# A change to a kernel

A Trainium2 kernel in raw Bass. Each change is traced through the code before it is run; then its result is given, and at the end why.

## The inputs

From the reference program:

~~~python
D_MODEL = 1024
BATCH = 1
SEQ = 512
DEPTH = 1
DEC_BATCH = 8
DEC_SEQ = 1
PAST_LEN = 512
PAGE_SIZE = 128
HEAD_DIM = 64
HEADS_PER_GROUP = 4
DIL_GROUPS = ((128, 1), (512, 4), (2048, 16))
N_ATT_GROUPS = len(DIL_GROUPS)
ATT_WIDTH = N_ATT_GROUPS * HEADS_PER_GROUP * HEAD_DIM
ATT_OUT = HEADS_PER_GROUP * HEAD_DIM
QBLOCK = 128
POOL_WINDOWS = (2, 4, 8, 16)
N_POOL_GROUPS = len(POOL_WINDOWS)
POOL_WIDTH = D_MODEL // 2
POOL_GROUP = POOL_WIDTH // N_POOL_GROUPS
POOL_BUF = max(POOL_WINDOWS) - 1
SSM_WIDTH = D_MODEL // 2
SSM_GROUP_CH = 16
SSM_GROUPS = SSM_WIDTH // SSM_GROUP_CH
SSM_STATE = 64
N_BRANCH = 3
IN_COLS = 3 * ATT_WIDTH + POOL_WIDTH + SSM_WIDTH + N_BRANCH * D_MODEL
SPLIT_POINTS = (ATT_WIDTH, 2 * ATT_WIDTH, 3 * ATT_WIDTH,
                3 * ATT_WIDTH + POOL_WIDTH, 3 * ATT_WIDTH + POOL_WIDTH + SSM_WIDTH)
D_FF = ((8 * D_MODEL + 3 * 256 - 1) // (3 * 256)) * 256
ALPHA = (2 * DEPTH) ** 0.25
BETA = (8 * DEPTH) ** -0.25
LN_EPS = 1e-5
~~~

The reference program's inputs, by name, type and shape:

~~~text
x_prompt: float32 [1, 512, 1024]
x_sample: float32 [8, 1, 1024]
cache_k_w128: float32 [1, 8, 128, 4, 64]
cache_v_w128: float32 [1, 8, 128, 4, 64]
cache_k_w512: float32 [1, 8, 512, 4, 64]
cache_v_w512: float32 [1, 8, 512, 4, 64]
cache_k_w2048: float32 [1, 8, 512, 4, 64]
cache_v_w2048: float32 [1, 8, 512, 4, 64]
state_pool: float32 [1, 8, 15, 512]
state_ssm_re: float32 [1, 8, 32, 64]
state_ssm_im: float32 [1, 8, 32, 64]
w_in: float32 [1, 1024, 6400]
pool_w: float32 [1, 4, 128, 128]
pool_scale: float32 [1, 512]
ssm_lambda_re: float32 [1, 32, 64]
ssm_lambda_im: float32 [1, 32, 64]
ssm_b_re: float32 [1, 32, 64, 16]
ssm_b_im: float32 [1, 32, 64, 16]
ssm_c_re: float32 [1, 32, 16, 64]
ssm_c_im: float32 [1, 32, 16, 64]
ssm_d: float32 [1, 512]
ssm_log_step: float32 [1, 32]
ssm_w_glu: float32 [1, 512, 512]
w_br_att: float32 [1, 256, 1024]
w_br_pool: float32 [1, 512, 1024]
w_br_ssm: float32 [1, 512, 1024]
w_out: float32 [1, 1024, 1024]
ln1_g: float32 [1, 1024]
ln1_b: float32 [1, 1024]
ffn_w_gate: float32 [1, 1024, 2816]
ffn_w_up: float32 [1, 1024, 2816]
ffn_w_down: float32 [1, 2816, 1024]
ln2_g: float32 [1, 1024]
ln2_b: float32 [1, 1024]
~~~

## The kernel

This version passes the check below. Parts that the changes do not touch are left out, as marked.

~~~python
import math
from contextlib import ExitStack
import numpy as np
import concourse.bass as bass
from concourse import mybir
F32 = mybir.dt.float32
F32R = mybir.dt.float32r
I32 = mybir.dt.int32
ALU = mybir.AluOpType
ACT = mybir.ActivationFunctionType
AX = mybir.AxisListType
P = 128
D = 1024
SEQ, DEC = 512, 8
T = SEQ + DEC
HALF = T // 2
KD = D // P
FF = 2816
KF = FF // P
ATT = 768
N_GROUPS, HEADS, E = 3, 4, 64
# ... lines 22 to 28 left out
NT = SEQ // P
CH = 8
NC = SEQ // CH
ALPHA = 2.0 ** 0.25
EPS = 1e-5
BIG = 1e30
# ... lines 35 to 44 stand in the diff
    if PAN_POOLB <= p < PAN_QKV or PAN_GLU <= p < PAN_SSMBR:
# ... lines 46 to 53 stand in the diff
def qkv_panel(p):
    n = p - PAN_QKV
    return (n % 9) // 3, n % 3, n // 9
# ... lines 57 to 65 left out
ATT_STEPS = [(h, i) for h in range(HEADS) for i in reversed(range(NT))]
def keys_of(g, i):
    return [kt for kt in range(NT) if kt <= i and (g or kt >= i - 1)]
def quads_of(n):
    blocks = [(g, kt) for g in range(N_GROUPS) for kt in keys_of(g, ATT_STEPS[n][1])]
# ... lines 71 to 102 left out
    at = slots.index((PAN_DEC + 2, 0))
# ... lines 104 to 111 left out
def build(nc, ins, outs):
    (x_prompt, x_sample, ck128, cv128, ck512, cv512, ck2048, cv2048, state_pool, ssm_re, ssm_im, w_in, pool_w,
     pool_scale, lam_re, lam_im, b_re, b_im, c_re, c_im, ssm_d, log_step, w_glu, w_br_att, w_br_pool,
     w_br_ssm, w_out, ln1_g, ln1_b, w_gate, w_up, w_down, ln2_g, ln2_b) = ins
# ... lines 116 to 121 left out
    with ctx:
        ctx.enter_context(nc.allow_non_contiguous_dma(reason="per-feature vectors: one element per partition"))
        place = [((nc.sbuf_base + 31) // 32) * 32]
        def at(name, shape, dt, offset=None):
            size = 4 * int(np.prod(shape[1:]))
            where = place[0] if offset is None else offset
            if offset is None:
                place[0] += (size + 31) // 32 * 32
            return nc.alloc_sbuf_tensor_at(name, shape, dt, offset=where)
        def region(size):
            where = place[0]
            place[0] += (size + 31) // 32 * 32
            return where
# ... lines 135 to 142 stand in the diff
        tw = at("tw", [P, 2, T], F32)
        ident = at("ident", [P, P], F32)
        ones = at("ones", [P, P], F32)
# ... lines 146 to 152 left out
        small = at("small", [P, 64], F32)
# ... lines 154 to 157 left out
        ln1g, ln1b, ln2g, ln2b = (vecs[:, 8 * n:8 * n + 8] for n in range(4))
# ... lines 159 to 165 left out
        r1, r2, r3 = region(36 * 1024), region(18432), region(16640)
        r_u, r_y, r4 = region(8320), region(8320), region(22784)
# ... lines 168 to 211 left out
        ya_hi = at("ya_hi", [P, 2, T], F32R, r_y)
        ya_lo = at("ya_lo", [P, 2, T], F32R, r_y + 4160)
# ... lines 214 to 217 left out
        sc = at("sc", [P, 2, 1280], F32, r4)
        ptr = at("ptr", [P, 2, 512], F32, r4 + 10240)
        tdi = at("tdi", [P, 512], I32, r4)
        m_hi = at("m_hi", [P, KD, T], F32R, r1)
        m_lo = at("m_lo", [P, KD, T], F32R, r1 + 16640)
# ... lines 223 to 230 stand in the diff
        def rows(a):
            return a.rearrange("p (h t) -> p h t", h=2)
        sems = {}
        def sem(name):
            if name not in sems:
                sems[name] = ctx.enter_context(nc.semaphore(name))
            return sems[name]
        raw_full = [sem(f"raw_full{n}") for n in range(RAW)]
        hi_done, lo_done = sem("hi_done"), sem("lo_done")
        panel_done = sem("panel_done")
        drained = [sem(f"drained{n}") for n in range(4)]
# ... lines 242 to 246 left out
        v_bra, v_brp, v_brs = w_view(w_br_att), w_view(w_br_pool), w_view(w_br_ssm)
        v_gate, v_up, v_down = w_view(w_gate), w_view(w_up), w_view(w_down)
        def panel_source(p):
            if p < PAN_POOL:
                return v_in[:, :, COL_SSM + P * p:COL_SSM + P * (p + 1)]
            if p < PAN_POOLG:
                c = COL_POOL + P * (p - PAN_POOL)
                return v_in[:, :, c:c + P]
            if p < PAN_POOLB:
                c = COL_GATE + D + P * (p - PAN_POOLG)
                return v_in[:, :, c:c + P]
            if p < PAN_QKV:
                return v_brp[:, :, P * (p - PAN_POOLB):P * (p - PAN_POOLB + 1)]
            if p < PAN_GLU:
                kind, g, hc = qkv_panel(p)
                c = (0, COL_K, COL_V)[kind] + 256 * g + P * hc
                return v_in[:, :, c:c + P]
# ... lines 264 to 270 stand in the diff
            return v_brs[:, :, c:c + P] if p % 2 else v_in[:, :, COL_GATE + 2 * D + c:COL_GATE + 2 * D + c + P]
# ... lines 272 to 281 stand in the diff
                sent[name] = sent.get(name, 0) + 16
                sp.dma_start(dst, src).then_inc(sem(name), 16)
            for p in range(RAW):
                load(p, p, panel_source(p), panel_blocks(p), None)
# ... lines 286 to 295 left out
            for dst, src in loads:
                sp.dma_start(dst, src).then_inc(par_in, 16)
# ... lines 298 to 304 left out
            for dst, src in loads:
                sp.dma_start(dst, src).then_inc(vec_in, 16)
            assert len(loads) == N_VEC
            def stack(ct):
                sp.wait_ge(sem("stack_zeros"), ct + 1)
                for q in range(4):
# ... lines 311 to 315 left out
                    sp.dma_start(ust[ct][0:32, q, 1, NC:], u_ssm[r, ct, SEQ:T]).then_inc(sem(f"stacked{ct}"), 16)
            def cache_load(n):
                g, cache = n % 3, (cache_k, cache_v)[n // 3]
                keys, step = (P, DILATION[g]) if g < 2 else (PAST // DILATION[2], DILATION[2])
# ... lines 320 to 326 stand in the diff
                        sp.wait_ge(sem("state_staged"), ct + 1)
                        for n, (prompt, sample) in enumerate(((ssmre_p, ssmre_s), (ssmim_p, ssmim_s))):
                            store(prompt[0, 0].rearrange("(a g) p -> a (g p)", g=2)[4 * ct:4 * ct + 4], st_out[0:4, n, :],
# ... lines 330 to 332 left out
                    if step == "pool_old":
                        sp.wait_ge(sem("pool_staged"), 1)
                        store(pool_p[0, 0], stage_dec[0:PBUF, :], "pool_sent")
                        store(pool_s[0].rearrange("b s c -> (b s) c"), stage_dec[PBUF:PBUF + DEC, :], "pool_sent")
                    if step[0] in ("v_tokens", "k_tokens"):
                        name, hc, i = step
                        sp.wait_ge(sem(name), NT * hc + i + 1)
                        c = slice(P * hc, P * hc + P)
                        for g in range(N_GROUPS):
                            if g or i == NT - 1:
                                dst = (vp, kp)[name == "k_tokens"][g][0, 0].rearrange("t h e -> t (h e)")
# ... lines 344 to 346 left out
                if p == 10:
                    sp.wait_ge(drained[0], 2)
                    sp.wait_ge(drained[1], 2)
# ... lines 350 to 355 left out
                if p == PAN_DEC + 6:
                    sp.wait_ge(sem("o_split"), len(ATT_STEPS))
                    for n in range(5):
                        cache_load(n)
                if p == PAN_DEC + 8:
                    sp.wait_ge(sem("reps_done"), 3)
                    for g in range(N_GROUPS):
                        store(ks[g][0].rearrange("b s h e -> b (s h e)"), reps[1][0:32:4, g, :], "reps_sent")
                        store(vs[g][0].rearrange("b s h e -> b (s h e)"), reps[2][0:32:4, g, :], "reps_sent")
                if p == PAN_DEC + 10:
                    sp.wait_ge(sem("cache_scored"), 1)
                    cache_load(5)
# ... lines 368 to 373 stand in the diff
            with sp.Fori(0, KD) as i:
                k0 = 0
                for j, blocks in enumerate(DOWN_K):
# ... lines 377 to 387 stand in the diff
        def _(pool):
            count = [0]
            def link(ins):
                count[0] += 1
                ins.then_inc(sem("pool_seq"), 1)
                pool.wait_ge(sem("pool_seq"), count[0])
            def lo(slot, raw_slot, blocks, n):
                pool.wait_ge(hi_done, n + 1)
                nc.gpsimd.tensor_tensor(w_lo[:, slot, 0:blocks * P], raw[:, raw_slot, 0:blocks * P],
                                        w_hi[:, slot, 0:blocks * P].bitcast(F32), ALU.subtract).then_inc(lo_done, 1)
            nc.gpsimd.memset(ones[:, :], 1.0).then_inc(consts, 1)
# ... lines 399 to 427 left out
            for p in range(2, PAN_OUT):
                lo(p % RING, p % RAW, panel_blocks(p), p)
# ... lines 430 to 449 stand in the diff
                            ins = mm(ps[:, 2 * out_pair + h, 0:HALF], w, x[:, k0 + k, HALF * h:HALF * (h + 1)],
                                     start=(first and k == 0 and m == 0), stop=(last and k == blocks - 1 and m == 2))
                    if inner is not None:
                        if k == blocks - 1:
# ... lines 454 to 459 stand in the diff
                if p >= 2:
                    pe.wait_ge(drained[p % 2], p // 2)
                multiply(p % RING, panel_blocks(p), hi, lo, p % 2, inner=p)
            pe.wait_ge(consts, 2)
            for c in range(KD):
                if c == 0:
                    pe.wait_ge(x_in, 16 * (NT + 1))
# ... lines 467 to 641 left out
            def scores(n, g):
                h, i = ATT_STEPS[n]
                r = slice(64 * (h % 2), 64 * (h % 2) + 64)
                if n % 8 == 0 and g == 0:
                    pe.wait_ge(sem("k_tokens"), NT * (n // 8 + 1))
# ... lines 647 to 681 left out
                if name in todo:
                    todo[name](*args)
# ... lines 684 to 753 stand in the diff
            def hi(slot, raw_slot, blocks, n, turn, used=None):
                act.wait_ge(raw_full[raw_slot], turn)
                if used is not None:
                    act.wait_ge(panel_done, used)
                A(w_hi[:, slot, 0:blocks * P], raw[:, raw_slot, 0:blocks * P], ACT.Copy).then_inc(hi_done, 1)
            def hi_static(p):
                if p < PAN_END:
                    hi(p % RING, p % RAW, panel_blocks(p), p, 16 * (p // RAW + 1), p - RING + 1 if p >= RING else None)
# ... lines 762 to 766 left out
            for c in range(KD):
                act.wait_ge(sem("x_turned"), c + 1)
                A(x_hi[:, c, 0:SEQ], ps[:, 4 + c % 4, :], ACT.Copy).then_inc(sem("x_high"), 1)
            act.wait_ge(sem("x_turned"), KD + 1)
            A(x_hi[:, :, SEQ:T], ps[:, 0, 0:DEC * KD].rearrange("p (c b) -> p c b", b=DEC), ACT.Copy).then_inc(sem("x_high"), 1)
# ... lines 772 to 776 left out
            def evacuate(p):
                if p >= PAN_ATTB or PAN_POOLB <= p < PAN_QKV:
                    return
                act.wait_ge(panel_done, p + 1)
                b = 2 * (p % 2)
                if p < PAN_POOL:
# ... lines 783 to 787 left out
                    A(u_ssm[:, p, SEQ:T], ps[:, b + 1, 252:260], ACT.Copy).then_inc(drained[p % 2], 1)
                elif p < PAN_POOLG:
                    A(rows(upool[:, p - PAN_POOL, 16:16 + T]), pair(p % 2), ACT.Copy).then_inc(drained[p % 2], 1)
                elif p < PAN_POOLB:
                    A(rows(z[:, p - PAN_POOLG, :]), pair(p % 2), ACT.Tanh, scale=0.5).then_inc(drained[p % 2], 1)
                elif p >= PAN_ATTG:
# ... lines 794 to 797 left out
                    A(rows(tga[:, p - PAN_ATTG, :]), pair(p % 2), ACT.Tanh, scale=0.5).then_inc(drained[p % 2], 1)
# ... lines 799 to 805 left out
                elif p < PAN_GLU:
# ... lines 807 to 812 left out
                    dst = (q_t[:, hc, g, :], k_t[:, hc, g, :], v_t[:, g, :])[kind]
# ... lines 814 to 883 left out
            def decode_softmax():
                act.wait_ge(sem("s32_done"), 1)
                A(sc32[:, 0:291], sc32[:, 0:291], ACT.Exp, bias=small[0:32, 1:2], scale=0.125,
                  accum_out=small[0:32, 2:3]).then_inc(sem("e32_done"), 1)
                act.wait_ge(sem("p_turned"), 1)
                A(pt32[:, 0:2, :], ps[:, 5, 0:64].rearrange("p (g c) -> p g c", g=2), ACT.Copy)
                A(pt32[0:32, 2, :], ps[0:32, 5, 64:96], ACT.Copy).then_inc(sem("p_copied"), 1)
# ... lines 891 to 896 left out
            def exp(n):
                act.wait_ge(sem("max_done"), n + 1)
                cols = P * sum(len(quad) for quad in quads_of(n))
                A(sc[:, n % 2, 0:cols], sc[:, n % 2, 0:cols], ACT.Exp, bias=small[:, 8 + n % 2:9 + n % 2], scale=0.125,
                  accum_out=small[:, 10 + n % 2:11 + n % 2]).then_inc(sem("exp_done"), 1)
            def probs(n, m):
# ... lines 903 to 905 left out
                if m < len(quads):
# ... lines 907 to 910 left out
                    A(ptr[:, turned % 2, 0:P * k], ps[:, 7, 0:P * k], ACT.Copy).then_inc(sem("pt_copied"), 1)
                else:
                    act.wait_ge(sem("pt_used"), turned)
                    r = slice(64 * (h % 2), 64 * (h % 2) + 64)
                    A(ya_hi[r, h // 2, P * i:P * i + P], ps[r, 6, 0:P], ACT.Copy).then_inc(sem("o_high"), 1)
# ... lines 916 to 927 left out
            for p in range(PAN_OUT):
                hi_static(p + LOOK)
                for k in range(panel_blocks(p)):
                    for step in INNER.get((p, k), []):
# ... lines 932 to 964 stand in the diff
                        q = PAN_FF + j + LOOK
                        hi(q % RING, q % RAW, 8, None, i * 32 + 16 * (q // RAW + 1), i * 4 + (q - RING + 1))
                    else:
                        hi_static(looks + j + LOOK)
                    act.wait_ge(panel_done, i * 4 + (PAN_FF + j + 1))
# ... lines 970 to 995 stand in the diff
            count = [0]
            told = {}
            def link(ins):
                count[0] += 1
                ins.then_inc(sem("dve_seq"), 1)
                dve.wait_ge(sem("dve_seq"), count[0])
            def tell(ins, name):
                told[name] = told.get(name, 0) + 1
                ins.then_inc(sem(name), 1)
                dve.wait_ge(sem(name), told[name])
# ... lines 1006 to 1026 left out
            def turn_params():
# ... lines 1028 to 1030 left out
                for n in range(2):
                    src = ps[:, 5 + n, :].rearrange("p (a g h) -> p a g h", g=2, h=16)
# ... lines 1033 to 1045 left out
            def params():
# ... lines 1047 to 1050 left out
                def stt(out, a, s, b, o1, o2):
                    link(V.scalar_tensor_tensor(v(out), v(a), s, v(b), o1, o2))
# ... lines 1053 to 1226 left out
            def pool_diff():
                dve.wait_ge(sem("pool_turned"), 1)
                for g, w in enumerate(POOL_W):
                    src = upool[:, g, 0:16 + SEQ]
                    n, size = 1, SEQ + 16
                    bufs = wide
                    cur, turn = src, 0
                    while n < w:
                        out = bufs[turn]
                        link(V.tensor_tensor(out[:, 2 * n - 1:size], cur[:, 2 * n - 1:size], cur[:, n - 1:size - n], ALU.add))
                        cur, turn, n = out, 1 - turn, 2 * n
# ... lines 1238 to 1316 left out
            def bias():
# ... lines 1318 to 1352 left out
            def branch(p):
                dve.wait_ge(panel_done, p + 1)
                if p < PAN_QKV:
                    n = p - PAN_POOLB
                    V.scalar_tensor_tensor(rows(z[:, n, :]), rows(z[:, n, :]), 1.0, pair(p % 2), ALU.add, ALU.mult
                                           ).then_inc(drained[p % 2], 1)
                elif p < PAN_ATTG:
                    n = (p - PAN_SSMBR) // 2
# ... lines 1361 to 1371 stand in the diff
                                           ALU.subtract).then_inc(sem("m_split"), 1)
            def glu(p):
                n = p - PAN_GLU
                dve.wait_ge(drained[p % 2], p // 2 + 1)
# ... lines 1376 to 1391 left out
            for step in AFTER[-1]:
                run(step)
            for p in range(PAN_OUT):
# ... lines 1395 to 1402 stand in the diff
                    run(step)
                if p == PAN_SSMBR - 1:
# ... lines 1405 to 1458 stand in the diff
        'ssm_lambda_re', 'ssm_lambda_im', 'ssm_b_re', 'ssm_b_im', 'ssm_c_re', 'ssm_c_im', 'ssm_d', 'ssm_log_step',
        'ssm_w_glu', 'w_br_att', 'w_br_pool', 'w_br_ssm', 'w_out', 'ln1_g', 'ln1_b', 'ffn_w_gate', 'ffn_w_up',
        'ffn_w_down', 'ln2_g', 'ln2_b']
_OUTS = ([(1, SEQ, D), (DEC, 1, D)] + [(1, 1, min(w, SEQ), HEADS, E) for w in WINDOWS for _ in range(2)]
# ... lines 1463 to 1469 left out
    arrays, ins, outs = {}, [], []
# ... lines 1471 to 1479 left out
~~~

## The check

Each version is built for the chip and then run in the instruction-level simulator with its race detector on. The run must end, and the outputs must be finite and agree with the reference within bounds. A version can fail by a data race, a semaphore race, a deadlock, NaN or inf, wrong values, a read of memory that it has not written, or a refusal by the build. The simulator fills memory that was never written with NaN and refuses most reads of bytes that still belong to an earlier tile.

## Change 1, to the kernel above

~~~diff
--- before.py
+++ after.py
@@ -35,10 +35,13 @@
 ROUND = 1.5 * 2.0 ** 23
 SLOPE = [[2.0 ** (-8.0 * (4 * g + h + 1) / 12) for h in range(HEADS)] for g in range(N_GROUPS)]
 PAN_SSM, PAN_POOL, PAN_POOLG, PAN_POOLB, PAN_QKV = 0, 4, 8, 16, 24
-PAN_GLU, PAN_SSMBR, PAN_ATTG, PAN_ATTB, PAN_OUT = 42, 46, 62, 70, 78
-PAN_FF, PAN_DOWN, PAN_END = 86, 130, 162
+PAN_GLU, PAN_SSMBR, PAN_ATTG, PAN_ATTB, PAN_OUT = 42, 46, 62, 70, 72
+PAN_FF, PAN_DOWN, PAN_END = 80, 124, 156
+OUT_ATTB, OUT_OUT = PAN_ATTB, PAN_ATTB + 8
+READ_FF = (OUT_OUT + 4) // 2
 DOWN_K = (6, 6, 5, 5)
 RAW, RING = 2, 4
+POOL_ADDS = (1, 3)
 SP_LAG = 8
 LOOK = 3
 def panel_blocks(p):
@@ -46,8 +49,6 @@
         return 4
     if PAN_SSMBR <= p < PAN_ATTG:
         return 8 if p % 2 == 0 else 4
-    if PAN_ATTB <= p < PAN_OUT:
-        return 2
     if p >= PAN_DOWN:
         return DOWN_K[(p - PAN_DOWN) % 4]
     return 8
@@ -135,8 +136,9 @@
         raw = at("raw", [P, RAW, 1024], F32)
         w_hi = at("w_hi", [P, RING, 1024], F32R)
         w_lo = at("w_lo", [P, RING, 1024], F32R)
-        x_hi = at("x_hi", [P, KD, T], F32R)
-        x_lo = at("x_lo", [P, KD, T], F32R)
+        r_xhi, r_xlo = region(4 * KD * T), region(4 * KD * T)
+        x_hi = at("x_hi", [P, KD, T], F32R, r_xhi)
+        x_lo = at("x_lo", [P, KD, T], F32R, r_xlo)
         r_z = region(4 * KD * T)
         z = at("z", [P, KD, T], F32, r_z)
         tg = at("tg", [P, 2, T], F32)
@@ -223,8 +225,15 @@
         assert r1 + 33280 <= r2
         f_hi = at("f_hi", [P, KF, T], F32R, r1)
         f_lo = at("f_lo", [P, KF, T], F32R, r1 + 45760)
-        ytok = [at(f"ytok{n}", [P, D], F32, r1 + 4096 * n) for n in range(2)]
-        assert r1 + 91520 <= r4 + 22784
+        (L_SHIFT, L_ACC, L_ACCQ, L_SQ, L_RSTD, L_OFF, L_MEAN) = (0, 1, 2, 3, 5, 6, 7)
+        lnr = at("lnr", [P, 8, T], F32, r2)
+        ztok = at("ztok", [P, NT, D], F32, r_xhi)
+        zdec = at("zdec", [DEC, D], F32, r_xlo)
+        gb = at("gb", [P, 2, D], F32, r1 + 91520)
+        stats = at("stats", [P, NT + 1, KD, 6], F32, r1 + 91520 + 8192)
+        mv = at("mv", [P, NT + 1, 2], F32, r1 + 91520 + 8192 + 960)
+        rn = at("rn", [P, 2, NT + 1], F32, r1 + 91520 + 8192 + 1024)
+        assert r1 + 91520 + 9280 <= r4 + 22784
         ps = ctx.enter_context(nc.psum_tensor("ps", [P, 8, 512], F32))
         def pair(n):
             return ps[:, 2 * n:2 * n + 2, 0:HALF]
@@ -264,7 +273,7 @@
             if p < PAN_SSMBR:
                 return v_glu[:, :, P * (p - PAN_GLU):P * (p - PAN_GLU + 1)]
             if p >= PAN_ATTB:
-                return v_bra[:, :, P * (p - PAN_ATTB):P * (p - PAN_ATTB + 1)]
+                return v_bra[:, :, 512 * (p - PAN_ATTB):512 * (p - PAN_ATTB + 1)]
             if p >= PAN_ATTG:
                 return v_in[:, :, COL_GATE + P * (p - PAN_ATTG):COL_GATE + P * (p - PAN_ATTG + 1)]
             c = (p - PAN_SSMBR) // 2 * P
@@ -272,10 +281,10 @@
         block = ctx.enter_context(nc.Block())
         @block.sync
         def _(sp):
-            def load(p, slot, src, blocks, wait):
+            def load(p, slot, src, blocks, wait, rows_of=None):
                 if wait is not None:
                     sp.wait_ge(lo_done, wait)
-                dst = raw[:, slot, 0:blocks * P].rearrange("p (k n) -> p k n", k=blocks)
+                dst = raw[:, slot, 0:blocks * P].rearrange("p (k n) -> p k n", k=rows_of or blocks)
                 sp.dma_start(dst, src).then_inc(raw_full[slot], 16)
             sent = {}
             def store(dst, src, name):
@@ -320,7 +329,7 @@
                 src = cache[g][0].rearrange("b (r s) h e -> r s b (h e)", s=step)[:, 0]
                 sp.dma_start(cbuf[n][0:keys, :, :], src).then_inc(sem(f"cache_in{n}"), 16)
             for p in range(RAW, PAN_OUT):
-                load(p, p % RAW, panel_source(p), panel_blocks(p), p - RAW + 1)
+                load(p, p % RAW, panel_source(p), panel_blocks(p), p - RAW + 1, 2 if p >= PAN_ATTB else None)
                 for step in AFTER.get(p - SP_LAG, []) + [x for k in range(8) for x in INNER.get((p - SP_LAG, k), [])]:
                     if step[0] == "ssm_out":
                         ct = step[1]
@@ -368,6 +377,10 @@
             with sp.Fori(0, KD // 2) as i:
                 for j in range(2):
                     load(None, j, v_out[:, :, bass.ds(i * (2 * P) + P * j, P)], 8, i * 2 + (PAN_OUT + j - RAW + 1))
+            sp.wait_ge(sem("decode_done"), 1)
+            sp.wait_ge(sem("reps_sent"), 16 * 2 * N_GROUPS)
+            for n, vec in enumerate((ln2_g, ln2_b)):
+                sp.dma_start(gb[:, n, :], vec[0].unsqueeze(0).broadcast_to([P, D])).then_inc(sem("gb_in"), 16)
             with sp.Fori(0, KF) as i:
                 for j, view in enumerate((v_gate, v_up)):
                     load(None, j, view[:, :, bass.ds(i * P, P)], 8, i * 2 + (PAN_FF + j - RAW + 1))
@@ -377,11 +390,14 @@
                     load(None, j % 2, v_down[:, k0:k0 + blocks, bass.ds(i * P, P)], blocks, i * 4 + (PAN_DOWN + j - RAW + 1))
                     k0 += blocks
             for i in range(NT + 1):
-                sp.wait_ge(sem("y_staged"), i + 1)
+                if i in POOL_ADDS:
+                    sp.wait_ge(sem("y_added_pool"), POOL_ADDS.index(i) + 1)
+                else:
+                    sp.wait_ge(sem("y_added"), len([n for n in range(i + 1) if n not in POOL_ADDS]))
                 if i < NT:
-                    store(y_p[0, P * i:P * i + P, :], ytok[i % 2][:, :], f"y_sent{i}")
+                    store(y_p[0, P * i:P * i + P, :], ztok[:, i, :], f"y_sent{i}")
                 else:
-                    store(y_s.rearrange("b s d -> (b s) d"), ytok[i % 2][0:DEC, :], f"y_sent{i}")
+                    store(y_s.rearrange("b s d -> (b s) d"), zdec[:, :], f"y_sent{i}")
             for name, value in sent.items():
                 sp.wait_ge(sem(name), value)
         @block.gpsimd
@@ -430,20 +446,33 @@
                 for step in AFTER.get(p - 4, []):
                     if step == "bias":
                         bias_tables()
-            with pool.Fori(0, (KD + 2 * KF) // 4) as i:
+            for p in range(PAN_OUT, PAN_FF + LOOK):
+                lo(p % RING, p % RAW, 8, p)
+            for c in range(KD):
+                pool.wait_ge(sem("x1_high"), c + 1)
+                nc.gpsimd.tensor_tensor(x_lo[:, c, :], z[:, c, :], x_hi[:, c, :].bitcast(F32), ALU.subtract
+                                        ).then_inc(sem("x1_split"), 1)
+            lo(LOOK % RING, LOOK % RAW, 8, PAN_FF + LOOK)
+            with pool.Fori(0, KF // 2 - 1) as i:
                 for j in range(4):
-                    lo((PAN_OUT + j) % RING, j % RAW, 8, i * 4 + (PAN_OUT + j))
+                    lo((PAN_FF + j) % RING, j % RAW, 8, i * 4 + (PAN_FF + 4 + j))
             with pool.Fori(0, KD) as i:
                 for j in range(4):
                     lo((PAN_DOWN + j) % RING, j % RAW, DOWN_K[j], i * 4 + (PAN_DOWN + j))
+            for n, t in enumerate(POOL_ADDS):
+                pool.wait_ge(sem("y_scaled"), t + 1)
+                nc.gpsimd.tensor_tensor(ztok[:, t, :], ztok[:, t, :], gb[:, 1, :], ALU.add).then_inc(sem("y_added_pool"), 1)
         @block.tensor
         def _(pe):
             mm = nc.tensor.matmul
             def tr(out, in_):
                 n = in_.partition_size()
                 return nc.tensor.transpose(out, in_, ident[0:n, 0:n])
-            def multiply(slot, blocks, hi, lo, out_pair, k0=0, first=True, last=True, inner=None):
+            def multiply(slot, blocks, hi, lo, out_pair, k0=0, first=True, last=True, inner=None,
+                         ready=None, middle=None):
                 for k in range(blocks):
+                    if ready is not None:
+                        pe.wait_ge(ready, k + 1)
                     wh, wl = (w[:, slot, P * k:P * k + P] for w in (w_hi, w_lo))
                     for m, (w, x) in enumerate(((wh, hi), (wh, lo), (wl, hi))):
                         for h in range(2):
@@ -454,6 +483,8 @@
                             ins.then_inc(panel_done, 1)
                         for step in INNER.get((inner, k), []):
                             run(step)
+                    if middle is not None and k == 4:
+                        middle()
                 return ins
             def panel(p, hi, lo, wait=True):
                 pe.wait_ge(lo_done, p + 1)
@@ -684,70 +715,91 @@
             for step in AFTER[-1]:
                 run(step)
             pe.wait_ge(sem("x_split"), KD + 1)
-            for p in range(PAN_OUT):
+            for p in range(PAN_ATTB):
                 if p == PAN_POOLB:
                     pe.wait_ge(sem("pool_split"), 4)
                 if p == PAN_GLU:
                     pe.wait_ge(sem("gelu_split_done"), 4)
                 if p == PAN_SSMBR + 1:
                     pe.wait_ge(sem("ys_split"), 4)
-                if p == PAN_ATTB:
-                    pe.wait_ge(sem("decode_done"), 1)
                 rows_of = (x_hi, x_lo)
                 if PAN_POOLB <= p < PAN_QKV:
                     rows_of = (yp_hi, yp_lo)
                 if PAN_GLU <= p < PAN_SSMBR or (PAN_SSMBR <= p < PAN_ATTG and p % 2):
                     rows_of = (ys_hi, ys_lo)
-                if PAN_ATTB <= p:
-                    rows_of = (ya_hi, ya_lo)
                 panel(p, *rows_of)
                 for step in AFTER.get(p, []):
                     run(step)
-            pe.wait_ge(sem("m_split"), KD)
-            with pe.Fori(0, KD // 4) as i:
-                for j in range(4):
-                    pe.wait_ge(lo_done, i * 4 + (PAN_OUT + j + 1))
-                    pe.wait_ge(drained[j % 2], i * 2 + (PAN_OUT + j) // 2)
-                    multiply((PAN_OUT + j) % RING, 8, m_hi, m_lo, j % 2).then_inc(panel_done, 1)
-            def norm_sums(n):
-                for c in range(KD):
-                    pe.wait_ge(sem("z_done"), KD * n + c + 1)
-                    for h in range(2):
-                        ins = mm(ps[:, 4 + h, 0:HALF], ones[:, :], z[:, c, HALF * h:HALF * (h + 1)],
-                                 start=c == 0, stop=c == KD - 1)
-                ins.then_inc(sem("sum_done"), 1)
-                for c in range(KD):
-                    pe.wait_ge(sem("squared"), KD * n + c + 1)
-                    for h in range(2):
-                        ins = mm(ps[:, 6 + h, 0:HALF], ones[:, :], tg[:, c % 2, HALF * h:HALF * (h + 1)],
-                                 start=c == 0, stop=c == KD - 1)
-                    ins.then_inc(sem("square_summed"), 1)
-            norm_sums(0)
-            pe.wait_ge(sem("x1_split"), KD)
+            pe.wait_ge(sem("decode_done"), 1)
+            for p in range(PAN_ATTB, PAN_OUT):
+                pe.wait_ge(lo_done, p + 1)
+                for o in range(4):
+                    n = OUT_ATTB + 4 * (p - PAN_ATTB) + o
+                    pe.wait_ge(drained[n % 2], n // 2)
+                    for k in range(2):
+                        wh, wl = (w[:, p % RING, 512 * k + P * o:512 * k + P * o + P] for w in (w_hi, w_lo))
+                        for m, (w, x) in enumerate(((wh, ya_hi), (wh, ya_lo), (wl, ya_hi))):
+                            for h in range(2):
+                                ins = mm(ps[:, 2 * (n % 2) + h, 0:HALF], w, x[:, k, HALF * h:HALF * (h + 1)],
+                                         start=k == 0 and m == 0, stop=k == 1 and m == 2)
+                    ins.then_inc(sem("att_out") if o < 3 else panel_done, 1)
+            def row_sum(n, row, start, stop):
+                for h in range(2):
+                    ins = mm(ps[:, 4 + 2 * n + h, 0:HALF], ones[:, :], row[:, HALF * h:HALF * (h + 1)], start=start, stop=stop)
+                return ins
+            def shift_sum():
+                pe.wait_ge(sem("four_summed"), 1)
+                row_sum(0, lnr[:, L_ACC, :], True, True).then_inc(sem("shift_formed"), 1)
+            for c in range(KD):
+                p, n = PAN_OUT + c, OUT_OUT + c
+                pe.wait_ge(lo_done, p + 1)
+                if c < 6:
+                    pe.wait_ge(drained[n % 2], n // 2)
+                else:
+                    pe.wait_ge(sem("centred"), c - 1)
+                multiply(p % RING, 8, m_hi, m_lo, n % 2, ready=sem("m_split") if c == 0 else None,
+                         middle=shift_sum if c == 4 else None).then_inc(panel_done, 1)
+            pe.wait_ge(sem("shift_read"), 1)
+            pe.wait_ge(sem("square_used"), KD - 1)
+            row_sum(0, lnr[:, L_ACC, :], True, False)
+            row_sum(1, lnr[:, L_ACCQ, :], True, False)
+            pe.wait_ge(sem("centred"), KD)
+            row_sum(0, z[:, KD - 1, :], False, True).then_inc(sem("sum_done"), 1)
+            pe.wait_ge(sem("squared"), KD)
+            row_sum(1, lnr[:, L_SQ + 1, :], False, True).then_inc(sem("square_summed"), 1)
             with pe.Fori(0, KF // 2) as i:
                 for j in range(4):
                     pe.wait_ge(lo_done, i * 4 + (PAN_FF + j + 1))
-                    pe.wait_ge(drained[j], i * 1 + (PAN_FF // 2 if j < 2 else 0))
-                    multiply((PAN_FF + j) % RING, 8, x_hi, x_lo, j).then_inc(panel_done, 1)
+                    if j < 2:
+                        pe.wait_ge(drained[j], i * 1 + READ_FF)
+                    else:
+                        pe.wait_ge(drained[j], i * 1 + 1)
+                    multiply((PAN_FF + j) % RING, 8, x_hi, x_lo, j, ready=sem("x1_split") if j == 0 else None
+                             ).then_inc(panel_done, 1)
             pe.wait_ge(sem("f_split"), KF)
-            with pe.Fori(0, KD // 2) as i:
+            def turn(o, read, free):
+                pe.wait_ge(drained[o], read)
+                pe.wait_ge(drained[2 + o], free)
+                for i in range(NT):
+                    tr(ps[:, 4 + 2 * o, P * i:P * i + P], tw[:, o, P * i:P * i + P])
+                tr(ps[0:DEC, 5 + 2 * o, 0:P], tw[:, o, SEQ:T]).then_inc(sem("z_turned"), 1)
+            def down_turn(i, first):
                 for o in range(2):
                     k0 = 0
                     for j, blocks in enumerate(DOWN_K):
                         pe.wait_ge(lo_done, i * 8 + (PAN_DOWN + 4 * o + j + 1))
                         if j == 0:
-                            pe.wait_ge(drained[o], i * 1 + (PAN_FF // 2 + KF // 2))
+                            pe.wait_ge(drained[o], i * 1 + (READ_FF + KF // 2))
                         multiply((PAN_DOWN + j) % RING, blocks, f_hi, f_lo, o, k0, j == 0, j == 3).then_inc(panel_done, 1)
                         k0 += blocks
-            norm_sums(1)
-            for i in range(NT + 1):
-                n = P if i < NT else DEC
-                if i >= 4:
-                    pe.wait_ge(sem("y_staged"), i - 3)
-                for c in range(KD):
-                    pe.wait_ge(sem("y_done"), c + 1)
-                    ins = tr(ps[0:n, 2 * (i % 4) + c // 4, P * (c % 4):P * (c % 4) + P], z[:, c, P * i:P * i + n])
-                ins.then_inc(sem("y_turned"), 1)
+                        if j == 0 and o == 1:
+                            turn(0, i * 1 + (READ_FF + KF // 2 + 1), i * 1 + (FF_READS + KF // 2))
+                        if j == 0 and o == 0 and not first:
+                            turn(1, i * 1 + (READ_FF + KF // 2), i * 1 + (FF_READS + KF // 2 - 1))
+            down_turn(0, True)
+            with pe.Fori(1, KD // 2) as i:
+                down_turn(i, False)
+            turn(1, READ_FF + KF // 2 + KD // 2, FF_READS + KF // 2 + KD // 2 - 1)
         @block.scalar
         def _(act):
             A = nc.scalar.activation
@@ -932,33 +984,43 @@
                         run(step)
                 evacuate(p)
                 if p >= PAN_ATTB:
-                    act.wait_ge(sem("m_summed"), p - PAN_ATTB + 1)
-                    A(m_hi[:, p - PAN_ATTB, :], z[:, p - PAN_ATTB, :], ACT.Copy, scale=0.5).then_inc(sem("m_high"), 1)
+                    for n in range(4 * (p - PAN_ATTB), 4 * (p - PAN_ATTB) + 4):
+                        act.wait_ge(sem("m_summed"), n + 1)
+                        A(m_hi[:, n, :], z[:, n, :], ACT.Copy, scale=0.5).then_inc(sem("m_high"), 1)
                 for step in AFTER.get(p, []):
                     run(step)
                 if p == PAN_SSMBR - 1:
                     for ct in range(4):
                         act.wait_ge(sem("glu_used"), 4)
                         high_rows(ys_hi, ct, 0.25).then_inc(sem("ys_high"), 1)
-            with act.Fori(0, KD // 4) as i:
-                for j in range(4):
-                    q = PAN_OUT + j + LOOK
-                    hi(q % RING, q % RAW, 8, None, i * 32 + 16 * (q // RAW + 1), i * 4 + (q - RING + 1))
-            def norm(n):
-                g_v, b_v = ((ln1g, ln1b), (ln2g, ln2b))[n]
-                for c in range(KD):
-                    act.wait_ge(sem("centred"), KD * n + c + 1)
-                    if c >= 2:
-                        act.wait_ge(sem("square_summed"), KD * n + c - 1)
-                    A(tg[:, c % 2, :], z[:, c, :], ACT.Square).then_inc(sem("squared"), 1)
-                act.wait_ge(sem("var_done"), n + 1)
-                A(tw[:, 1, :], tw[:, 0, :], ACT.Sqrt).then_inc(sem("std_done"), 1)
-                for c in range(KD):
-                    act.wait_ge(sem("scaled"), KD * n + c + 1)
-                    if n == 0:
-                        A(x_hi[:, c, :], z[:, c, :], ACT.Identity, bias=b_v[:, c:c + 1],
-                          scale=g_v[:, c:c + 1]).then_inc(sem("x1_high"), 1)
-            norm(0)
+            def square(c):
+                act.wait_ge(sem("centred"), c + 1)
+                if c >= 2:
+                    act.wait_ge(sem("square_used"), c - 1)
+                A(lnr[:, L_SQ + c % 2, :], z[:, c, :], ACT.Square).then_inc(sem("squared"), 1)
+            for c in range(KD):
+                hi_static(PAN_OUT + c + LOOK)
+                if c == 4:
+                    for n in range(4):
+                        square(n)
+                if c > 4:
+                    square(c - 1)
+            square(KD - 1)
+            act.wait_ge(drained[3], 1)
+            A(lnr[:, L_SQ, :], lnr[:, L_RSTD, :], ACT.Sqrt, bias=small[:, 48:49]).then_inc(sem("std_done"), 1)
+            def offset(c):
+                if c == 0:
+                    act.wait_ge(sem("offset_done"), 1)
+                else:
+                    act.wait_ge(sem("x1_full"), c - 1)
+                A(lnr[:, L_SQ + c % 2, :], lnr[:, L_OFF, :], ACT.Identity, bias=ln1b[:, c:c + 1],
+                  scale=ln1g[:, c:c + 1]).then_inc(sem("offset_row"), 1)
+            offset(0)
+            for c in range(KD):
+                if c + 1 < KD:
+                    offset(c + 1)
+                act.wait_ge(sem("x1_full"), c + 1)
+                A(x_hi[:, c, :], z[:, c, :], ACT.Copy).then_inc(sem("x1_high"), 1)
             def ff_turn(i, looks):
                 for j in range(4):
                     if looks is None:
@@ -970,26 +1032,39 @@
                     if j % 2 == 0:
                         A(rows(tg[:, j // 2, :]), pair(j), ACT.Tanh, scale=0.5).then_inc(sem("f_tanh"), 1)
                     else:
-                        act.wait_ge(drained[j], i * 1 + ((PAN_FF // 2 if j == 1 else 0) + 1))
+                        act.wait_ge(drained[j], i * 1 + ((READ_FF if j == 1 else FF_READS) + 1))
                         A(f_hi[:, bass.ds(i * 2 + j // 2, 1), :], tw[:, bass.ds(j // 2, 1), :], ACT.Copy,
                           scale=0.5).then_inc(sem("f_high"), 1)
             with act.Fori(0, KF // 2 - 1) as i:
                 ff_turn(i, None)
             ff_turn(KF // 2 - 1, PAN_DOWN - 4)
-            with act.Fori(0, KD - 1) as i:
-                for j in range(4):
-                    q = PAN_DOWN + j + LOOK
-                    hi(q % RING, q % RAW, panel_blocks(q), None, i * 32 + 16 * (q // RAW + 1), i * 4 + (q - RING + 1))
-            for j in range(4):
-                hi_static(PAN_END - 4 + j + LOOK)
-            norm(1)
-            for i in range(NT + 1):
-                n = P if i < NT else DEC
-                act.wait_ge(sem("y_turned"), i + 1)
-                if i >= 2:
-                    act.wait_ge(sem(f"y_sent{i - 2}"), 16)
-                A(ytok[i % 2][0:n, :].rearrange("p (h c) -> p h c", h=2), ps[0:n, 2 * (i % 4):2 * (i % 4) + 2, :],
-                  ACT.Copy).then_inc(sem("y_staged"), 1)
+            def to_rows(o, output):
+                act.wait_ge(sem("z_turned"), output)
+                c = bass.ds(output * P - P, P)
+                A(ztok[:, :, c], ps[:, 4 + 2 * o, :].rearrange("p (t c) -> p t c", t=NT), ACT.Copy)
+                A(zdec[:, c], ps[0:DEC, 5 + 2 * o, 0:P], ACT.Copy).then_inc(drained[2 + o], 1)
+            def down_turn(i, first, looks):
+                for j in range(8):
+                    if looks is None:
+                        q = PAN_DOWN + j + LOOK
+                        hi(q % RING, q % RAW, panel_blocks(q), None, i * 64 + 16 * (q // RAW + 1), i * 8 + (q - RING + 1))
+                    else:
+                        hi_static(looks + j + LOOK)
+                    if j == 5:
+                        to_rows(0, i * 2 + 1)
+                    if j == 1 and not first:
+                        to_rows(1, i * 2)
+            down_turn(0, True, PAN_DOWN)
+            with act.Fori(1, KD // 2 - 1) as i:
+                down_turn(i, False, None)
+            down_turn(KD // 2 - 1, False, PAN_END - 8)
+            to_rows(1, KD)
+            act.wait_ge(sem("var2_done"), 1)
+            A(rn[:, 0, :], mv[:, :, 1], ACT.Sqrt, bias=small[:, 48:49]).then_inc(sem("std2_done"), 1)
+            act.wait_ge(sem("rstd2_done"), 1)
+            for t in range(NT + 1):
+                row, n = (ztok[:, t, :], P) if t < NT else (zdec[:, :], DEC)
+                A(row, row, ACT.Identity, bias=rn[0:n, 1, t:t + 1], scale=rn[0:n, 0, t:t + 1]).then_inc(sem("y_normed"), 1)
         @block.vector
         def _(dve):
             V = nc.vector
@@ -1361,11 +1436,16 @@
                     dve.wait_ge(drained[0], p // 2 + 1)
                     link(V.scalar_tensor_tensor(rows(tw[:, 0, :]), rows(tg[:, n % 2, :]), 1.0, pair(1), ALU.add, ALU.mult))
                     V.tensor_tensor(z[:, n, :], z[:, n, :], tw[:, 0, :], ALU.add).then_inc(drained[1], 1)
-                else:
-                    n, b = p - PAN_ATTB, p % 2
+            def att_branch(p):
+                for n in range(4 * (p - PAN_ATTB), 4 * (p - PAN_ATTB) + 4):
+                    b, v = n % 2, OUT_ATTB + n
+                    if n % 4 < 3:
+                        dve.wait_ge(sem("att_out"), 3 * (p - PAN_ATTB) + n % 4 + 1)
+                    else:
+                        dve.wait_ge(panel_done, p + 1)
                     V.scalar_tensor_tensor(rows(tw[:, b, :]), rows(tga[:, n, :]), 1.0, pair(b), ALU.add, ALU.mult
                                            ).then_inc(drained[b], 1)
-                    dve.wait_ge(drained[b], p // 2 + 1)
+                    dve.wait_ge(drained[b], v // 2 + 1)
                     tell(V.tensor_tensor(z[:, n, :], z[:, n, :], tw[:, b, :], ALU.add), "m_summed")
                     dve.wait_ge(sem("m_high"), n + 1)
                     V.scalar_tensor_tensor(m_lo[:, n, :], z[:, n, :], 0.5, m_hi[:, n, :].bitcast(F32), ALU.mult,
@@ -1395,8 +1475,10 @@
                 for k in range(panel_blocks(p)):
                     for step in INNER.get((p, k), []):
                         run(step)
-                if PAN_POOLB <= p < PAN_QKV or (PAN_SSMBR <= p < PAN_ATTG and p % 2) or p >= PAN_ATTB:
+                if PAN_POOLB <= p < PAN_QKV or (PAN_SSMBR <= p < PAN_ATTG and p % 2):
                     branch(p)
+                if p >= PAN_ATTB:
+                    att_branch(p)
                 if PAN_GLU <= p < PAN_SSMBR:
                     glu(p)
                 for step in AFTER.get(p, []):
@@ -1405,54 +1487,109 @@
                     for ct in range(4):
                         dve.wait_ge(sem("ys_high"), ct + 1)
                         low_rows(ys_lo, ys_hi, ct, 0.25, "ys_split")
-            def residual(i, j, p_ready, per, base_drained, dest_base):
-                c = bass.ds(i * per + j, 1)
-                dve.wait_ge(panel_done, p_ready)
-                b = j % 2
-                V.scalar_tensor_tensor(rows(tw[:, b, :]), x_hi[:, c, :].bitcast(F32).rearrange("p o (h t) -> p (o h) t", h=2),
-                                       ALPHA, pair(b), ALU.mult, ALU.add).then_inc(drained[b], 1)
-                dve.wait_ge(drained[b], base_drained)
-                V.scalar_tensor_tensor(z[:, c, :], x_lo[:, c, :].bitcast(F32), ALPHA, tw[:, b:b + 1, :], ALU.mult, ALU.add
-                                       ).then_inc(sem("z_done"), 1)
-            with dve.Fori(0, KD // 4) as i:
-                for j in range(4):
-                    residual(i, j, i * 4 + (PAN_OUT + j + 1), 4, i * 2 + ((PAN_OUT + j) // 2 + 1), 0)
-            def norm(n):
-                g_v, b_v = ((ln1g, ln1b), (ln2g, ln2b))[n]
-                dve.wait_ge(sem("sum_done"), n + 1)
-                link(V.tensor_scalar(rows(tw[:, 0, :]), pair(2), 1.0 / D, None, ALU.mult))
-                for c in range(KD):
-                    tell(V.tensor_tensor(z[:, c, :], z[:, c, :], tw[:, 0, :], ALU.subtract), "centred")
-                dve.wait_ge(sem("square_summed"), KD * (n + 1))
-                tell(V.tensor_scalar(rows(tw[:, 0, :]), pair(3), 1.0 / D, EPS, ALU.mult, ALU.add), "var_done")
-                dve.wait_ge(sem("std_done"), n + 1)
-                link(V.reciprocal(tw[:, 0, :], tw[:, 1, :]))
-                for c in range(KD):
-                    tell(V.tensor_tensor(z[:, c, :], z[:, c, :], tw[:, 0, :], ALU.mult), "scaled")
-                    if n == 0:
-                        link(V.tensor_scalar(tw[:, 1, :], z[:, c, :], g_v[:, c:c + 1], b_v[:, c:c + 1], ALU.mult, ALU.add))
-                        dve.wait_ge(sem("x1_high"), c + 1)
-                        tell(V.tensor_tensor(x_lo[:, c, :], tw[:, 1, :], x_hi[:, c, :].bitcast(F32), ALU.subtract), "x1_split")
-                    else:
-                        tell(V.tensor_scalar(z[:, c, :], z[:, c, :], g_v[:, c:c + 1], b_v[:, c:c + 1], ALU.mult, ALU.add),
-                             "y_done")
-            norm(0)
+            stt = V.scalar_tensor_tensor
+            acc, accq, shift = lnr[:, L_ACC, :], lnr[:, L_ACCQ, :], lnr[:, L_SHIFT, :]
+            def add_square(c):
+                dve.wait_ge(sem("squared"), c + 1)
+                sq = lnr[:, L_SQ + c % 2, :]
+                if c == 0:
+                    tell(V.tensor_copy(accq, sq), "square_used")
+                else:
+                    tell(V.tensor_tensor(accq, accq, sq, ALU.add), "square_used")
+            V.memset(small[:, 48:49], EPS)
+            for c in range(KD):
+                p, b = PAN_OUT + c, (OUT_OUT + c) % 2
+                x_c = [x[:, c, :].bitcast(F32) for x in (x_hi, x_lo)]
+                if c < 4:
+                    if c == 0:
+                        dve.wait_ge(sem("m_high"), KD)
+                    link(V.tensor_tensor(z[:, c, :], x_c[0], x_c[1], ALU.add))
+                    dve.wait_ge(panel_done, p + 1)
+                    stt(rows(z[:, c, :]), rows(z[:, c, :]), ALPHA, pair(b), ALU.mult, ALU.add).then_inc(drained[b], 1)
+                    dve.wait_ge(drained[b], (OUT_OUT + c) // 2 + 1)
+                    if c == 1:
+                        link(V.tensor_tensor(acc, z[:, 0, :], z[:, 1, :], ALU.add))
+                    elif c == 2:
+                        link(V.tensor_tensor(acc, acc, z[:, c, :], ALU.add))
+                    elif c == 3:
+                        tell(V.tensor_tensor(acc, acc, z[:, c, :], ALU.add), "four_summed")
+                        dve.wait_ge(sem("shift_formed"), 1)
+                        tell(V.tensor_scalar(rows(shift), pair(2), 1.0 / (4 * P), None, ALU.mult), "shift_read")
+                        for n in range(4):
+                            tell(V.tensor_tensor(z[:, n, :], z[:, n, :], shift, ALU.subtract), "centred")
+                        link(stt(acc, shift, -4.0, acc, ALU.mult, ALU.add))
+                        for n in range(4):
+                            add_square(n)
+                else:
+                    link(V.tensor_tensor(z[:, c, :], x_c[0], x_c[1], ALU.add))
+                    link(stt(z[:, c, :], z[:, c, :], ALPHA, shift, ALU.mult, ALU.subtract))
+                    dve.wait_ge(panel_done, p + 1)
+                    tell(V.tensor_tensor(rows(z[:, c, :]), rows(z[:, c, :]), pair(b), ALU.add), "centred")
+                    if c < KD - 1:
+                        link(V.tensor_tensor(acc, acc, z[:, c, :], ALU.add))
+                        add_square(c)
+            mean, rstd, off = (lnr[:, n, :] for n in (L_MEAN, L_RSTD, L_OFF))
+            dve.wait_ge(sem("sum_done"), 1)
+            V.tensor_scalar(rows(mean), pair(2), 1.0 / D, None, ALU.mult).then_inc(drained[2], 1)
+            dve.wait_ge(drained[2], 1)
+            link(V.tensor_tensor(off, mean, mean, ALU.mult))
+            dve.wait_ge(sem("square_summed"), 1)
+            stt(rows(rstd), pair(3), 1.0 / D, rows(off), ALU.mult, ALU.subtract).then_inc(drained[3], 1)
+            dve.wait_ge(sem("std_done"), 1)
+            link(V.reciprocal(rstd, lnr[:, L_SQ, :]))
+            tell(stt(off, mean, -1.0, rstd, ALU.mult, ALU.mult), "offset_done")
+            for c in range(KD):
+                link(stt(z[:, c, :], z[:, c, :], ln1g[:, c:c + 1], rstd, ALU.mult, ALU.mult))
+                dve.wait_ge(sem("offset_row"), c + 1)
+                tell(V.tensor_tensor(z[:, c, :], z[:, c, :], lnr[:, L_SQ + c % 2, :], ALU.add), "x1_full")
             with dve.Fori(0, KF // 2) as i:
                 for j in range(2):
                     c = bass.ds(i * 2 + j, 1)
                     dve.wait_ge(sem("f_tanh"), i * 2 + (j + 1))
                     V.scalar_tensor_tensor(rows(tw[:, j, :]), rows(tg[:, j, :]), 1.0, pair(2 * j), ALU.add, ALU.mult
                                            ).then_inc(drained[2 * j], 1)
-                    dve.wait_ge(drained[2 * j], i * 1 + ((PAN_FF // 2 if j == 0 else 0) + 1))
+                    dve.wait_ge(drained[2 * j], i * 1 + ((READ_FF if j == 0 else FF_READS) + 1))
                     dve.wait_ge(panel_done, i * 4 + (PAN_FF + 2 * j + 2))
                     V.tensor_tensor(rows(tw[:, j, :]), rows(tw[:, j, :]), pair(2 * j + 1), ALU.mult).then_inc(drained[2 * j + 1], 1)
                     dve.wait_ge(sem("f_high"), i * 2 + (j + 1))
                     V.scalar_tensor_tensor(f_lo[:, c, :], tw[:, j:j + 1, :], 0.5, f_hi[:, c, :].bitcast(F32), ALU.mult,
                                            ALU.subtract).then_inc(sem("f_split"), 1)
-            with dve.Fori(0, KD // 2) as i:
-                for j in range(2):
-                    residual(i, j, i * 8 + (PAN_DOWN + 4 * j + 4), 2, i * 1 + (PAN_FF // 2 + KF // 2 + 1), 0)
-            norm(1)
+            def statistics(o, output, read):
+                dve.wait_ge(drained[2 + o], read)
+                for t in range(NT + 1):
+                    row, n = (ztok[:, t, :], P) if t < NT else (zdec[:, :], DEC)
+                    ins = V.bn_stats(stats[0:n, t, bass.ds(output - 1, 1), :], row[:, bass.ds(output * P - P, P)])
+                return ins
+            def down_turn(i, first):
+                for o in range(2):
+                    if o == 1:
+                        statistics(0, i * 2 + 1, i * 1 + (FF_READS + KF // 2 + 1))
+                    elif not first:
+                        statistics(1, i * 2, i * 1 + (FF_READS + KF // 2))
+                    dve.wait_ge(panel_done, i * 8 + (PAN_DOWN + 4 * o + 4))
+                    V.scalar_tensor_tensor(rows(tw[:, o, :]), z[:, bass.ds(i * 2 + o, 1), :].rearrange("p o (h t) -> p (o h) t", h=2),
+                                           ALPHA, pair(o), ALU.mult, ALU.add).then_inc(drained[o], 1)
+                    dve.wait_ge(drained[o], i * 1 + (READ_FF + KF // 2 + 1))
+            V.memset(mv[:, :, :], 0.0)
+            down_turn(0, True)
+            with dve.Fori(1, KD // 2) as i:
+                down_turn(i, False)
+            link(statistics(1, KD, FF_READS + KF // 2 + KD // 2))
+            for t in range(NT + 1):
+                n = P if t < NT else DEC
+                ins = V.bn_aggr(mv[0:n, t, :], stats[0:n, t, :, :])
+            tell(ins, "var2_done")
+            dve.wait_ge(sem("std2_done"), 1)
+            link(V.reciprocal(rn[:, 0, :], rn[:, 0, :]))
+            tell(V.scalar_tensor_tensor(rn[:, 1, :], mv[:, :, 0], -1.0, rn[:, 0, :], ALU.mult, ALU.mult), "rstd2_done")
+            dve.wait_ge(sem("gb_in"), 32)
+            for t in range(NT + 1):
+                row, n = (ztok[:, t, :], P) if t < NT else (zdec[:, :], DEC)
+                dve.wait_ge(sem("y_normed"), t + 1)
+                tell(V.tensor_tensor(row, row, gb[0:n, 0, :], ALU.mult), "y_scaled")
+                if t not in POOL_ADDS:
+                    tell(V.tensor_tensor(row, row, gb[0:n, 1, :], ALU.add), "y_added")
+FF_READS = 1
 N_PAR, N_VEC = 11, 8
 _INS = ['x_prompt', 'x_sample', 'cache_k_w128', 'cache_v_w128', 'cache_k_w512', 'cache_v_w512', 'cache_k_w2048',
         'cache_v_w2048', 'state_pool', 'state_ssm_re', 'state_ssm_im', 'w_in', 'pool_w', 'pool_scale',
~~~

### Trace

1. The diff, in order.
- Constants: ATTB shrinks to panels 70 and 71; OUT is 72..79, FF 80..123, DOWN 124..155. `OUT_OUT = 78`, `READ_FF = 41`.
- ATTB panels have 8 blocks (two k rows of 512 columns).
- Allocations: x_hi and x_lo become regions; ztok and zdec alias them; lnr sits at r2; gb, stats, mv, rn sit in r4.
- SP: reshaped ATTB load, gb load behind `decode_done` and `reps_sent`, new y stores.
- Pool: unrolled `lo`, x1 split, two final adds.
- PE: att panels, row sums, token transposes in the down loop.
- ACT and DVE: matching layer norms, `to_rows`, `bn_stats`.

2. Do the panel numbers agree with the rings? 72, 80 and 124 are multiples of 4, so slot `j % RING` is right in each loop. ATTB load: `raw[:, slot, 0:1024]` viewed as 2 by 512, source 512 wide from column `512 * (p - PAN_ATTB)`; PE reads column `512 * k + P * o`. Consistent.

3. Pool `lo` count: static 72..82, then 83 (slot 3, raw 1), then `KF // 2 - 1` = 10 trips of n = 84..123, then 32 down. ACT `hi`: p=71 reaches 74, the OUT loop 75..82, ff trips 0..9 give 83..122, the last turn 123..126, and down 127 onward with +64 and +8 per trip. All panels appear once on each side.

4. Is there a cycle at lo(83), which stands behind the x1 split? FF panels 80..82 have their `lo` already. hi(83) comes after ACT's x1_high loop, and Pool needs only x1_high. No cycle.

5. `drained[0]` and `drained[1]`: 35 after panel 69. Att output n=70 waits 35; DVE waits `v // 2 + 1` = 36; n=77 leaves 39. OUT c=0 waits 39, c=2 waits 40, c=4 waits 41; DVE increments only for c<4, ending at 41. c=6 waits `centred` 5, which is c=4's read of the same pair; c=7 waits 6. FF trip 0 waits 41, which does not cover c=6 and c=7, but j=0 also waits `x1_split`, downstream of all eight `centred`; j=1 follows it on the PE.

6. `drained[2]` and `drained[3]`: mean and variance reads make 1; FF waits i+1 and DVE brings both to 12. `FF_READS` is a module global bound before build is called.

7. Att panel handshake: `att_out` is 3 per panel, and the fourth output uses panel_done. At p=70 ACT first does hi_static(73), needing panel_done 70; then four m_high. DVE waits each m_high before the next output. hi_static(74) needs 71. Everything advances.

8. Norm 1. Shift: at c=4, k=4 the PE waits `four_summed`, given by DVE at c=3 once panel_done is 76, already reached. It writes banks 4 and 5 while panel 76 writes pair 0. DVE changes acc only after `shift_read`; the later restart in those banks waits on it. Squares: ACT square(2) waits square_used 1, and DVE's add_square(0) needs only squared 1. PE sums wait square_used 7 for acc and accq over c=0..6; c=7 is added from z and row `L_SQ + 1`, written by square(7). Each h has its own bank, so the start flag clears no other open group; the Trainium skill's PSUM page gives the region as one bank.

9. Arithmetic: acc minus four shifts is the centred sum; variance is E[z²] minus mean²; EPS comes from small column 48, set by memset long before Sqrt. x1 is z·g·rstd plus g·(−mean·rstd)+b. Row 3 is rewritten by offset(0) only after `offset_done`, behind the reciprocal. offset(c) waits `x1_full` c−1, freeing slot c−2. Correct.

10. Does f overwrite lnr too soon? r2 is r1+36864 and f_lo starts at r1+45760, inside row 4. DVE writes it after its own row reads; ACT's last offset precedes its first tanh, which DVE awaits. PE row reads ended before. Earlier tenants of r2 lie in omitted lines; the first lnr write follows panel_done 74, behind `decode_done` on the PE.

11. gb occupies r4+2944 to r4+11136. SP waits decode_done and reps_sent 96 = 6 stores × 16. FF loads queue behind it, so DVE's mv and stats writes are ordered too. End: 91520+9280 = 100800, below 111360.

12. Down. turn(0) at trip i waits drained[0] ≥ 53+i and drained[2] ≥ 12+i; turn(1) in trip i≥1 waits drained[1] ≥ 52+i and drained[3] ≥ 11+i. The final waits 56 and 15. ACT increments once per `to_rows`: 12 to 16. Trip 1: turn(1) needs 53 and 12, both met. All match.

13. Could the down loop lock? ACT's j=5 look-ahead needs panel_done 129+8i, meaning panel j=4 done, just before turn(0); `to_rows(0)` then needs that turn. Panels 5..7 have their hi from ACT j=2..4. At j=1 it needs panel j=0, just before turn(1). DVE's statistics(0) wait does not hold the stt which feeds turn(0). No cycle.

14. tw reuse: DVE's stt for o=0 in trip i+1 waits panel_done past turn(0) of trip i; for o=1 likewise past turn(1). Matmuls complete in order, by the skill's TensorE page. ztok over x_hi: the first write follows z_turned, after f_split, so x_hi readers are finished.

15. Final rows. `bn_stats` writes [n,1,6] from [n,128]; operands are in SBUF, on VectorE. All eight column groups are filled, and mv for unused decode partitions is zeroed. Pool adds rows 1 and 3 after y_scaled 2 and 4, which imply gb_in. SP waits y_added 1, 2, 3 for i=0, 2, 4, against exactly three increments. Sound.

16. SP's step loop now ends at p=71, so AFTER entries are served to panel 63 rather than 69, and `p == PAN_DEC + 10` must be at most 71. PAN_DEC is in omitted lines; nothing printed shows a loss.

17. Every printed count closes. The riskiest new access is FF's write to pairs 0 and 1 after c=6 and c=7 skipped `drained`; `ready=sem("x1_split") if j == 0` closes it. Residual risk lies in omitted schedule and layout lines and the bn_stats shape. The forecast is a pass.

Verdict before the run: it passes the check (chance of passing: 77 in 100).

### Result

The version passed the check.

## Why change 1 passed

A near version failed with a data race:

~~~text
RaceCondition: Single-core race (core 0)
WRITE(small_65) without proper synchronization with prior op WRITE(small_65) which is DVE instruction #872, but this WRITE is only synchronized with DVE instructions through #871.
Prior Instruction I-9318 : DVE TensorCopy wait:S[var_done]>=1 out=[dt.float32@small_65_set+49:[[64, 128], [1, 1]]] in=[dt.float32@small_65_set+48:[[64, 128], [1, 1]]]  update:S[drained2]++1
Current Instruction I-9319 : DVE TensorCopy out=[dt.float32@small_65_set+49:[[64, 128], [1, 1]]] in=[dt.float32@small_65_set+48:[[64, 128], [1, 1]]]  update:S[drained3]++1
~~~

From that version to this one (the hunks that bear on the fault; 8 others are left out):

~~~diff
--- before.py
+++ after.py
@@ -753,9 +754,12 @@
                 p, n = PAN_OUT + c, OUT_OUT + c
                 pe.wait_ge(lo_done, p + 1)
-                pe.wait_ge(drained[n % 2], n // 2)
+                if c < 6:
+                    pe.wait_ge(drained[n % 2], n // 2)
+                else:
+                    pe.wait_ge(sem("centred"), c - 1)
                 multiply(p % RING, 8, m_hi, m_lo, n % 2, ready=sem("m_split") if c == 0 else None,
                          middle=shift_sum if c == 4 else None).then_inc(panel_done, 1)
             pe.wait_ge(sem("shift_read"), 1)
-            pe.wait_ge(sem("seven_summed"), 1)
+            pe.wait_ge(sem("square_used"), KD - 1)
             row_sum(0, lnr[:, L_ACC, :], True, False)
             row_sum(1, lnr[:, L_ACCQ, :], True, False)
@@ -1003,5 +1007,5 @@
                     square(c - 1)
             square(KD - 1)
-            act.wait_ge(sem("var_done"), 1)
+            act.wait_ge(drained[3], 1)
             A(lnr[:, L_SQ, :], lnr[:, L_RSTD, :], ACT.Sqrt, bias=small[:, 48:49]).then_inc(sem("std_done"), 1)
             def offset(c):
@@ -1522,18 +1526,14 @@
                     dve.wait_ge(panel_done, p + 1)
                     tell(V.tensor_tensor(rows(z[:, c, :]), rows(z[:, c, :]), pair(b), ALU.add), "centred")
-                    V.tensor_copy(small[:, 49:50], small[:, 48:49]).then_inc(drained[b], 1)
                     if c < KD - 1:
                         link(V.tensor_tensor(acc, acc, z[:, c, :], ALU.add))
                         add_square(c)
-                    if c == KD - 2:
-                        tell(V.tensor_copy(small[:, 49:50], small[:, 48:49]), "seven_summed")
             mean, rstd, off = (lnr[:, n, :] for n in (L_MEAN, L_RSTD, L_OFF))
             dve.wait_ge(sem("sum_done"), 1)
-            link(V.tensor_scalar(rows(mean), pair(2), 1.0 / D, None, ALU.mult))
+            V.tensor_scalar(rows(mean), pair(2), 1.0 / D, None, ALU.mult).then_inc(drained[2], 1)
+            dve.wait_ge(drained[2], 1)
             link(V.tensor_tensor(off, mean, mean, ALU.mult))
             dve.wait_ge(sem("square_summed"), 1)
-            tell(stt(rows(rstd), pair(3), 1.0 / D, rows(off), ALU.mult, ALU.subtract), "var_done")
-            for n in (2, 3):
-                V.tensor_copy(small[:, 49:50], small[:, 48:49]).then_inc(drained[n], 1)
+            stt(rows(rstd), pair(3), 1.0 / D, rows(off), ALU.mult, ALU.subtract).then_inc(drained[3], 1)
             dve.wait_ge(sem("std_done"), 1)
             link(V.reciprocal(rstd, lnr[:, L_SQ, :]))
~~~

The easiest place to break is the release of a PSUM pair after its VectorE read. In this version the reading instruction itself carries the release: the mean's `tensor_scalar` ends in `.then_inc(drained[2], 1)`, and the variance `stt` ends in `.then_inc(drained[3], 1)`. DVE waits `drained[2]` before using the mean, and ACT waits `drained[3]` before Sqrt.

The near version gave `var_done` from the variance op. It then ran `for n in (2, 3):` with two copies into `small[:, 49:50]`, only to increment the two semaphores. The message names exactly these: I-9318 updates drained2 and I-9319 updates drained3, both writing column 49 with no wait between them. The second is synchronized only through #871, the first being #872.

The deciding rule comes from the message: two writes of the same bytes on DVE need a wait or an explicit drain between them. The Trainium skill's VectorE page measures only same-engine read-after-write, which agrees in spirit.

The other scratch copies are gone too. For c = 6 and 7 the PE waits `centred` 5 and 6, the reads of c = 4 and 5 themselves, so `drained` stops at 41 and `READ_FF` is 41.

On a chip both near copies would write the same EPS, and no printed line reads column 49; harm there is unlikely, not run.

The trace in hindsight. The forecast was right. Steps 5, 6 and 12 decided it: the recounts give 39 rising to 41 on `drained[0]` and `drained[1]`, 1 rising to 12 and then 16 on `drained[2]` and `drained[3]`, and final turn waits of 56 and 15.

The trace counted these releases, but did not examine adjacent DVE writes to the same bytes, the rule that sank the near version.

Steps 10 and 16 rested on left-out lines, for the earlier tenants of r2 and for PAN_DEC; the pass settles both for the simulator, together with the `bn_stats` shape left open in step 17.

To carry over. When a change moves semaphore releases in a VectorE sequence, check whether the reading instruction carries the increment or a scratch write does, and whether two such writes of the same bytes stand with no wait or explicit drain between them.
